# A change to a kernel

A Trainium2 kernel in raw Bass. Each change is traced through the code before it is run; then its result is given, and at the end why.

## The inputs

From the reference program:

~~~python
D_MODEL = 2048
BATCH = 1
SEQ = 256
DEPTH = 1
N_BRANCH = 4
BRANCH_W = 1024
POOL_W = BRANCH_W
POOL_WINDOWS = (2, 4, 8, 16)
POOL_GROUPS = len(POOL_WINDOWS)
POOL_GW = POOL_W // POOL_GROUPS
SGU_W = BRANCH_W
SGU_HEADS = 8
SGU_HD = SGU_W // SGU_HEADS
CHUNK = 128
N_Q_HEADS = 16
N_KV_HEADS = 2
Q_PER_KV = N_Q_HEADS // N_KV_HEADS
HEAD_DIM = 64
ATTN_W = N_Q_HEADS * HEAD_DIM
KV_W = N_KV_HEADS * HEAD_DIM
WINDOW = 128
BLOCK = 128
NUM_BUCKETS = 32
MAX_DISTANCE = 128
CONV_W = BRANCH_W
CONV_K = 31
ALPHA = (2 * DEPTH) ** 0.25
BETA = (8 * DEPTH) ** -0.25
LN_EPS = 1e-5
IN_SPLITS = (POOL_W, POOL_W,
             SGU_W, SGU_W, SGU_W,
             ATTN_W, KV_W, KV_W, ATTN_W,
             2 * CONV_W, CONV_W,
             N_BRANCH * D_MODEL)
D_IN = sum(IN_SPLITS)
SPLIT_POINTS = [int(p) for p in np.cumsum(IN_SPLITS)[:-1]]
MEM_LEN = 256
EPS = 1e-6
NEG = -1e30
BIG = 1e30
NSA_HEADS = 8
NSA_KV_HEADS = 2
NSA_GROUP = NSA_HEADS // NSA_KV_HEADS
NSA_DK = 128
def setup_inputs(seed=0):
    out = dict(first_inputs(seed))
    for name, value in second_inputs(seed + 1).items():
        if name != "x":
            out[name + "_2"] = value
    return out
def setup_inputs(seed=0):
    import zlib
    import numpy as np
    out = dict(_drawn_inputs(seed))
    spreads = {}
    factors = {'pool_scale': 5.426,
     'sgu_ln_g': 8.0,
     'sgu_ln_b': 8.0,
     'sgu_b': 4.556,
     'attn_sinks': 8.0,
     'rel_bias': 4.983,
     'conv_b': 8.0,
     'conv_ln_g': 6.306,
     'conv_ln_b': 6.868,
     'g_q_2': 3.012,
     'g_kc_2': 7.906,
     'g_ks_2': 5.666,
     'g_kw_2': 5.455,
     'b_gk_2': 3.682,
     'g_gla_out_2': 3.175,
     'g_cross_2': 8.0,
     'g_mem_2': 8.0,
     'g_cq_2': 8.0,
     'g_ck_2': 8.0,
     'g_ffn_2': 8.0}
    for name, (base, spread) in spreads.items():
        noise = np.random.default_rng([zlib.crc32(name.encode()), seed]).standard_normal(out[name].shape)
        drawn = base * np.exp(spread * noise) if base else spread * noise
        out[name] = jnp.asarray(drawn.astype(out[name].dtype))
    for name, factor in factors.items():
        out[name] = (out[name] * factor).astype(out[name].dtype)
    return out
~~~

## The kernel

This version passes the check below. Parts that the changes do not touch are left out, as marked.

~~~python
import math
from contextlib import ExitStack
import concourse.bass as bass
import numpy as np
from concourse import mybir
F32 = mybir.dt.float32
F32R = mybir.dt.float32r
ALU = mybir.AluOpType
ACT = mybir.ActivationFunctionType
AX = mybir.AxisListType.X
P = 128
NT = 2
D = 2048
KB = 1024
NR = 5
NH = 4
ALPHA = 2.0 ** 0.25
LN_EPS = 1e-5
RMS_EPS = 1e-6
BRANCH = 1024
NEG = -1e30
AHEAD = 4.0
COLS = [range(0, 4), range(4, 9), range(9, 16)]
SLOPES = [2.0 ** -(h + 1) for h in range(8)]
def offsets(sizes):
    at, out = 0, {}
    for name, n in sizes:
        out[name] = (at, at + n)
        at += n
    return out, at
PP, PP_N = offsets([("conv_w", 248), ("conv_b", 8), ("sgu_b", 8), ("g_mix", 16), ("g_mem", 16), ("g_cross", 16),
                    ("g_ffn", 16), ("pool_scale", 8), ("g_q", 1), ("g_kc", 1), ("g_ks", 1), ("g_kw", 1), ("g_cq", 1),
                    ("g_ck", 1), ("g_nsa", 1), ("g_gla", 2), ("pe_k", 32), ("pe_v", 32), ("sinks", 16),
                    ("b_gate", 24)])
CC, CC_N = offsets([("ident", 128), ("upper", 256), ("sel", 144), ("diag", 128), ("anyvis", 2), ("cmp", 240),
                    ("dist", 256), ("fold", 30)])
S1 = dict(kv=(6144, 6400), q0=(5120, 5632), q1=(5632, 6144), cg0=(6400, 6912), cg1=(6912, 7424),
          dg0=(8448, 8960), dv0=(7424, 7936), dg1=(8960, 9472), dv1=(7936, 8448), dd0=(9472, 9984),
          dd1=(9984, 10496), v0=(3072, 3584), v1=(3584, 4096), u0=(2048, 2560), u1=(2560, 3072),
          bg0=(4096, 4608), bg1=(4608, 5120), a0=(0, 512), a1=(512, 1024), ag0=(1024, 1536), ag1=(1536, 2048))
for _i in range(4):
    for _n in range(4):
        S1[f"g{_i}{_n}"] = (10496 + _i * D + _n * 512, 10496 + _i * D + _n * 512 + 512)
S2 = dict(ql=(2584, 3096), kl=(3096, 3608), vl0=(3608, 4120), vl1=(4120, 4632), rl0=(4648, 5160), rl1=(5160, 5672),
          q0=(0, 512), q1=(512, 1024), kcvc=(1024, 1536), ksvs=(1536, 2048), kwvw=(2048, 2560))
class Count:
    def __init__(self, sem):
        self.sem, self.value, self.when = sem, 0, {}
def due(tok):
    if tok is None:
        return 0.0
    if isinstance(tok, list):
        return max([due(x) for x in tok] + [0.0])
    return tok[0].when.get(tok[1], 0.0)
def elements(pattern):
    n = 1
    for _, size in pattern.ap[1:]:
        n *= size
    return n
def estimate(made, kind):
    done = made.ins
    n = max([elements(done.outs[0])] + [elements(x) for x in done.ins[:1]])
    if kind == "dve":
        return 0.16 + n / 960
    if kind == "act":
        return 0.2 + n / 1200
    n = elements(done.outs[0])
    if done.is_transpose:
        return 0.109
    kind = done.ins[0].dtype
    if kind == F32R:
        return (n + 32) / 2400 if n > 96 else 0.213
    if kind == F32:
        return 2 * max(0.11, n / 1200)
    return 0.107 + n / 2400
class Lane:
    def __init__(self, engine, sem, kind):
        self.engine, self.count, self.waited = engine, Count(sem), {}
        self.now, self.kind = 0.0, kind
    def wait(self, *tokens):
        for tok in tokens:
            if tok is None:
                continue
            if isinstance(tok, list):
                self.wait(*tok)
                continue
            count, value = tok
            self.now = max(self.now, due(tok) + 0.1)
            if self.waited.get(count, 0) < value:
                self.waited[count] = value
                self.engine.wait_ge(count.sem, value)
    def do(self, fn, *tokens):
        self.wait(*tokens)
        self.count.value += 1
        made = fn(self.engine)
        self.now += estimate(made, self.kind)
        self.count.when[self.count.value] = self.now
        made.then_inc(self.count.sem, 1)
        return (self.count, self.count.value)
    def then(self, fn, *tokens):
        return self.do(fn, self.last(), *tokens)
    def silent(self, fn):
        self.now += estimate(fn(self.engine), self.kind)
    def last(self):
        return (self.count, self.count.value)
    def dma(self, out, in_, count, *tokens):
        self.wait(*tokens)
        count.value += 16
        self.engine.dma_start(out, in_).then_inc(count.sem, 16)
        return (count, count.value)
def build(nc, dr, out):
    ctx = ExitStack()
    with ctx:
        body(nc, dr, out, ctx)
def body(nc, dr, out, ctx):
    def sem(name):
        return ctx.enter_context(nc.semaphore(name))
# ... lines 118 to 121 left out
    def region(name, kib):
        where[name] = cursor[0]
        cursor[0] += int(kib * KB)
# ... lines 125 to 145 left out
    region("st", 0.875)
    assert cursor[0] <= end, (cursor[0], end)
    names = [0]
    def at(reg, shape, dt=F32, off=0, name=None):
        names[0] += 1
        return nc.alloc_sbuf_tensor_at(name or f"t{names[0]}_{reg}", [P] + list(shape), dt, offset=where[reg] + int(off))
    raw = at("raw", [NR, 1024])
    whi = at("whi", [NH, 1024], F32R)
    wlo = at("wlo", [NH, 1024], F32R)
    pp = at("pp", [PP_N])
    cc = at("cc", [CC_N])
    def par(name, a=0, b=None):
        lo, hi = PP[name]
        return pp[:, lo + a:(hi if b is None else lo + b)]
    def con(name, a=0, b=None):
        lo, hi = CC[name]
        return cc[:, lo + a:(hi if b is None else lo + b)]
    ident = con("ident")
    banks = [ctx.enter_context(nc.psum_tensor(f"ps{i}", [P, 512], F32)) for i in range(8)]
    V = Lane(nc.vector, sem("s_dve"), "dve")
    S = Lane(nc.scalar, sem("s_act"), "act")
    T = Lane(nc.tensor, sem("s_pe"), "pe")
    SP = Lane(nc.sync, sem("s_sp"), "sp")
    def ready(*toks):
        while max([due(x) for x in toks]) > T.now - 0.6:
            yield
    raw_landed = [Count(sem(f"s_raw{i}")) for i in range(NR)]
    n_loads = [0]
    def load(dst, src, *tokens):
        n_loads[0] += 1
        return SP.dma(dst, src, Count(sem(f"s_load{n_loads[0]}")), *tokens)
    bg_free = {b: None for b in (4, 5, 6, 7)}
    flags = {}
# ... lines 179 to 181 left out
        def __init__(self, pool, ring):
            self.pool, self.turn, self.tok = pool, 0, None
            self.lo, self.n, self.at = ring[0], ring[1], 0
        def start(self):
            self.tok = [V.last(), S.last(), T.last()]
        def bank(self):
            b = self.pool[self.turn % len(self.pool)]
            self.turn += 1
            T.wait(bg_free[b])
            return b
        def freed(self):
            return bg_free[self.pool[self.turn % len(self.pool)]]
        def stat(self, n):
            if self.at + n > self.n:
                self.at = 0
            a = self.lo + self.at
            self.at += n
            return st[:, a:a + n]
        def v(self, *fns, after=None, n=None):
            V.wait(self.tok, after)
            for fn in fns:
                tok = V.do(fn)
            self.tok = tok
            return tok
        def s(self, *fns, after=None, n=None):
            S.wait(self.tok, after)
            for fn in fns:
                tok = S.do(fn)
            self.tok = tok
            return tok
        def pe(self, fns, after=None):
            T.wait(self.tok, after)
            for fn in fns[:-1]:
                T.silent(fn)
            self.tok = T.do(fns[-1])
            return self.tok
    class Operand:
        def __init__(self, reg, kts, off=0):
            self.hi = at(reg, [kts, 256], F32R, off)
            self.lo = at(reg, [kts, 256], F32R, off + kts * 1024)
            self.ready = [None] * kts
    def split_into(op, kt, n, src, tok, scale=1.0, scales=None, behind=None):
        if scales is None:
            a = S.do(lambda e: e.activation(op.hi[:, kt:kt + n, :], src, ACT.Copy, scale=scale), tok, behind)
            b = V.do(lambda e: e.scalar_tensor_tensor(out=op.lo[:, kt:kt + n, :], in0=src, scalar=scale,
                                                      in1=op.hi[:, kt:kt + n, :].bitcast(F32), op0=ALU.mult,
                                                      op1=ALU.subtract), a, behind)
        else:
            for k in range(n):
                sc = scales(kt + k)
# ... lines 232 to 241 left out
    def turn_start(c, kt, src, tok):
        b = c.bank()
        ps = banks[b][:].rearrange("p (k n) -> p k n", k=2)
        T.wait(tok)
        for k in range(2):
            for t in range(NT):
                fn = lambda e, k=k, t=t: e.transpose(ps[:, k, t * P:(t + 1) * P], src(t, kt + k), ident)
                if k == 1 and t == 1:
                    got = T.do(fn)
                else:
                    T.silent(fn)
        return b, ps, got
    def turn_seq(c, op, kts, src, tok, scale=1.0, scales=None, behind=None):
        def finish():
            k0, b, ps, got = pend.pop()
            c.tok = bg_free[b] = split_into(op, k0, 2, ps, got, scale, scales, behind)
# ... lines 258 to 267 left out
    units, chunks = [], []
    def unit(name, w, n, kts, op, use, rows=None, need=(), k0=0, flip=False):
        u = dict(name=name, w=w, n=n, kts=kts, op=op, use=use, rows=rows, index=len(units),
                 need=need, k0=k0, flip=flip)
        per = w.shape[2]
        assert kts % per == 0 and per * n <= 1024, (name, kts, per, n)
        for c in range(kts // per):
            chunks.append((u, c, per))
        units.append(u)
# ... lines 277 to 281 left out
    def pump(most=10 ** 6):
        while sent[0] < min(most, len(chunks)) and (sent[0] < NR or sent[0] - NR in raw_free):
            d = sent[0]
            u, c, per = chunks[d]
            n = per * u["n"]
            tok = SP.dma(raw[:, d % NR, 0:n], u["w"][c].rearrange("p k n -> p (k n)"), raw_landed[d % NR],
                         raw_free.get(d - NR))
            ch_split[d] = ("raw", tok)
            sent[0] += 1
    hl = {"n": 0, "pe": {}}
    hl_slot = {}
    def split_chunk(d):
        u, c, per = chunks[d]
        tok = ch_split[d][1]
        if u["rows"] is not None:
            return
        n = per * u["n"]
        k = hl["n"]
        hl["n"] += 1
        hl_slot[d] = k
        free = hl["pe"].get(k - NH)
        s = k % NH
        a = S.do(lambda e: e.activation(whi[:, s, 0:n], raw[:, d % NR, 0:n], ACT.Copy), tok, free)
# ... lines 305 to 309 left out
    def pe_chunk(d):
# ... lines 311 to 313 left out
        first, last = c == 0, (c + 1) * per == u["kts"]
        if u["rows"] is not None:
            if first:
                T.wait(slot_free[i][0], slot_free[i][1])
            w = raw[:, d % NR, 0:per * n].rearrange("p (k n) -> p k n", n=n)
            for k in range(per):
# ... lines 320 to 322 left out
                if k == per - 1:
                    tok = T.do(fn)
                else:
                    T.silent(fn)
            raw_free[d] = tok
# ... lines 328 to 336 left out
            T.wait(op.ready[u["k0"] + c * per + k])
        toks = []
        if u["flip"]:
            T.wait(slot_free[i][0], slot_free[i][1])
            for k in range(per):
                at_ = slice(k * n, k * n + P)
                for j, (w, x) in enumerate(((whi, op.hi), (whi, op.lo), (wlo, op.hi))):
                    fn = lambda e, x=x, w=w, k=k, j=j, at_=at_: e.matmul(
                        banks[2 * i][:, 0:256], w[:, s, at_], x[:, k, :], start=(k == 0 and j == 0),
                        stop=(k == per - 1 and j == 2))
                    if k == per - 1 and j == 2:
                        tok = T.do(fn)
                    else:
                        T.silent(fn)
            step()
            hl["pe"][hl_slot[d]] = tok
            slot_free[i] = [u["use"](0, banks[2 * i], tok)] * 2
            flags[u["name"]] = True
            return
        for t in range(NT):
            if first:
                T.wait(slot_free[i][t])
            bk = banks[2 * i + t]
            for k in range(per):
                kt = c * per + k
                for j, (x, w) in enumerate(((op.hi, h), (op.lo, h), (op.hi, l))):
                    fn = lambda e, x=x, w=w, kt=kt, k=k, t=t, j=j, bk=bk: e.matmul(
                        bk[:, 0:n], x[:, u["k0"] + kt, t * P:(t + 1) * P], w[:, k, :],
                        start=(kt == 0 and j == 0), stop=(kt == u["kts"] - 1 and j == 2))
                    if k == per - 1 and j == 2:
                        toks.append(T.do(fn))
                    else:
                        T.silent(fn)
            if t == 0:
                step()
        hl["pe"][hl_slot[d]] = toks[1]
        if last:
            for t in range(NT):
                slot_free[i][t] = u["use"](t, banks[2 * i + t], toks[t])
            flags[u["name"]] = True
    def inverse_rms(c, x, scratch, r, r3, width, after=None):
        n = int(np.prod(x.shape[1:]))
        c.v(lambda e: e.tensor_tensor(scratch, x, x, ALU.mult), after=after, n=n)
        c.v(lambda e: e.tensor_reduce(r3, scratch, AX, ALU.add), n=n)
        c.v(lambda e: e.tensor_scalar(r, r, 1.0 / width, RMS_EPS, ALU.mult, ALU.add), n=8)
        c.s(lambda e: e.activation(r, r, ACT.Sqrt), n=1800)
        return c.v(lambda e: e.reciprocal(r, r), n=8)
    def norm(c, x, scratch, after=None, extra=None):
        rows, lead, width = x.shape[0], list(x.shape[1:-1]), x.shape[-1]
        n = int(np.prod(lead))
        r = c.stat(n)[0:rows, :]
        r3 = r if len(lead) == 1 else r.rearrange("p (a b) -> p a b", a=lead[0])
        inverse_rms(c, x, scratch, r, r3, width, after)
        c.v(lambda e: e.tensor_tensor(x, x, r3.unsqueeze(len(lead) + 1).to_broadcast([rows] + lead + [width]),
                                      ALU.mult), n=n * width)
        return c.tok
    def root(c, r, eps):
        c.v(lambda e: e.tensor_scalar(r, r, eps, None, ALU.add), n=8)
        c.s(lambda e: e.activation(r, r, ACT.Sqrt), n=1800)
        return c.v(lambda e: e.reciprocal(r, r), n=8)
    def turn_start_in_place(c, buf, col, tok):
        b = c.bank()
        T.wait(tok)
        for k in range(2):
            for t in range(NT):
                fn = lambda e, k=k, t=t: e.transpose(banks[b][:, k * 256 + t * P:k * 256 + (t + 1) * P],
                                                     buf[:, t, col + k * P:col + (k + 1) * P], ident)
                got = T.do(fn) if (k and t) else T.silent(fn)
        return b, got
    def turn_in_place(c, jobs):
        def finish():
            (buf, col, tok, scale, *other), b, got = pend.pop()
            dst = other[0] if other else buf[:, :, col:col + 256]
            src = banks[b][:].rearrange("p (k n) -> p k n", k=2)
            if scale is None:
                fn = lambda e: e.activation(dst, src, ACT.Copy)
            else:
                fn = lambda e: e.activation(dst, src, ACT.Copy, scale=scale)
            c.tok = bg_free[b] = S.do(fn, got)
        pend = []
        for job in jobs:
            if len(c.pool) == 1 and pend:
                finish()
            yield from ready(job[2], *[bg_free[b] for b in c.pool if len(c.pool) == 1])
            pend.insert(0, (job,) + turn_start_in_place(c, job[0], job[1], job[2]))
            if len(pend) > 1:
                finish()
            yield
        finish()
    def attend(c, nh, nk, scores, bias, L, PT, values, emit, factor=None, sinks=None, gate=(),
               rows=None):
        yield from ready(c.tok, c.freed())
        b = c.bank()
        c.pe([lambda e, h=h: e.matmul(banks[b][:, h * nk:(h + 1) * nk], scores(h)[0], scores(h)[1], start=True,
                                      stop=True) for h in range(nh)])
        yield
        L3 = L[:, 0:nh * nk].rearrange("p (h k) -> p h k", h=nh)
        src = banks[b][:, 0:nh * nk].rearrange("p (h k) -> p h k", h=nh)
        if bias is not None:
            bg_free[b] = c.v(*bias(src, L3))
            src = L3
        mx, nm, sm = c.stat(nh), c.stat(nh), c.stat(nh)
        c.v(lambda e: e.tensor_reduce(mx, src, AX, ALU.max), n=nh * nk)
        if sinks is not None:
            ex = c.stat(nh)
            c.v(lambda e: e.tensor_tensor(mx, mx, sinks, ALU.max), n=8)
            c.v(lambda e: e.tensor_tensor(ex, sinks, mx, ALU.subtract),
                lambda e: e.tensor_scalar(nm, mx, -1.0, None, ALU.mult), n=8)
        elif rows is not None:
            c.v(lambda e: e.scalar_tensor_tensor(out=nm, in0=mx, scalar=-1.0, in1=rows[0], op0=ALU.mult,
                                                 op1=ALU.mult), after=rows[1])
        else:
            c.v(lambda e: e.tensor_scalar(nm, mx, -1.0, None, ALU.mult), n=8)
        fns = [lambda e, h=h: e.activation(L3[:, h, :], src[:, h, :], ACT.Exp, bias=nm[:, h:h + 1],
                                           scale=rows[0][:, h:h + 1] if rows else 1.0,
                                           accum_out=sm[:, h:h + 1]) for h in range(nh)]
        if sinks is not None:
# ... lines 454 to 465 left out
        if sinks is not None:
            r = V.do(lambda e: e.tensor_tensor(sm, sm, ex, ALU.add), r)
        r = V.do(lambda e: e.reciprocal(sm, sm), r)
        if factor is not None:
            r = V.do(lambda e: e.tensor_tensor(sm, sm, factor, ALU.mult), r)
# ... lines 471 to 475 left out
        b = c.bank()
        w = values(0, 0).shape[-1]
        nkt = nk // P
        c.pe([lambda e, h=h, k=k: e.matmul(banks[b][:, h * w:(h + 1) * w], PT[:, (h * nkt + k) * P:(h * nkt + k + 1) * P],
# ... lines 480 to 507 left out
    py = at("H0", [NT, 1024])
# ... lines 509 to 511 left out
    G = at("W", [NT, 512])
    yc, yd = Operand("Y0a", 8), Operand("Y1a", 8)
    yb, ya = Operand("Y0a", 8), Operand("Y1a", 8)
    X = at("H0", [NT, D])
    mop = Operand("A", 16)
    def in1(name, use, need=()):
        lo, hi = S1[name]
        unit(name, dr["w_in"][name], hi - lo, 16, xop, use, need=need)
    def keep(dst, name, free=None):
        def use(t, ps, tok):
            d = dst(t)
            last_use[name] = S.do(lambda e: e.activation(d, ps[:, 0:d.shape[-1]], ACT.Copy), tok,
                                  last_use[free] if free else last_use["x_split"])
            return last_use[name]
        return use
    def keep_silu(dst, name, free=None):
        def use(t, ps, tok):
            d = dst(t)
            a = S.do(lambda e: e.activation(d, ps[:], ACT.Tanh, scale=0.5), tok,
                     last_use[free] if free else last_use["x_split"])
            last_use[name] = V.do(lambda e: e.scalar_tensor_tensor(out=d, in0=d, scalar=1.0, in1=ps[:], op0=ALU.add,
                                                                   op1=ALU.mult), a)
            return last_use[name]
        return use
    def halves_of(buf):
        return [lambda t, i=i: buf[:, t, i * 512:(i + 1) * 512] for i in range(2)]
# ... lines 538 to 542 left out
    def use_dg(i):
        def use(t, ps, tok):
            d = glu[:, t, i * 512:(i + 1) * 512]
            last_use[f"dg{i}{t}"] = S.do(lambda e: e.activation(d, ps[:], ACT.Tanh, scale=0.5), tok)
            return last_use[f"dg{i}{t}"]
        return use
    def use_dv(i):
        def use(t, ps, tok):
            d = glu[:, t, i * 512:(i + 1) * 512]
            r = V.do(lambda e: e.scalar_tensor_tensor(out=d, in0=d, scalar=1.0, in1=ps[:], op0=ALU.add,
                                                      op1=ALU.mult), tok, last_use[f"dg{i}{t}"])
            last_use[f"dv{i}"] = r
            return r
        return use
# ... lines 557 to 559 left out
    def branch_units(i, op, first):
        for n in range(4):
            def use_g(t, ps, tok):
                last_use[f"G{t}"] = S.do(lambda e: e.activation(G[:, t, :], ps[:], ACT.Tanh, scale=0.5), tok,
                                         last_use.get(f"G{t}"))
                return last_use[f"G{t}"]
            def use_b(t, ps, tok, n=n):
                m = merged[:, t, n * 512:(n + 1) * 512]
                d = m if first else G[:, t, :]
                r = V.do(lambda e: e.scalar_tensor_tensor(out=d, in0=G[:, t, :], scalar=1.0, in1=ps[:], op0=ALU.add,
                                                          op1=ALU.mult), tok, last_use[f"G{t}"])
                last_use[f"G{t}"] = r
                if not first:
                    last_use[f"G{t}"] = V.do(lambda e: e.tensor_tensor(m, m, G[:, t, :], ALU.add), r,
                                             last_use[f"m{n}"])
                last_use[f"m{n}"] = last_use[f"G{t}"]
                return r
# ... lines 577 to 588 left out
    for i, d in enumerate(halves_of(pa)):
        in1(f"a{i}", keep(d, f"a{i}", "conv"))
    for i, d in enumerate(halves_of(pg)):
        in1(f"ag{i}", keep_silu(d, f"ag{i}", "conv"))
    branch_units(1, yb, False)
    branch_units(0, ya, False)
    def use_out(n):
        def use(t, ps, tok):
            d = X[:, t, n * 512:(n + 1) * 512]
            r = V.do(lambda e: e.scalar_tensor_tensor(out=d, in0=d, scalar=ALPHA, in1=ps[:], op0=ALU.mult,
                                                      op1=ALU.add), tok, last_use["x"])
            last_use["wo"] = r
            return r
        return use
# ... lines 603 to 605 left out
    def until(*names_):
        while not all(flags.get(x) for x in names_):
            yield
    def bias_table():
# ... lines 610 to 649 left out
    def attention_part(c, parity):
        yield from until("attn_start", "B1")
        c.tok = last_use["attn_start"]
        L, PT = LP1[:, 2 * parity, :], LP1[:, 2 * parity + 1, :]
        p0 = 64 * parity
        for t in range(NT):
            nk = P * (t + 1)
            nh = 512 // nk
            for g0 in [8 * g + parity + 2 * i for g in range(2) for i in range(0, 4, nh)]:
                heads = slice(g0, g0 + 2 * nh - 1, 2)
                g = g0 // 8
                def bias(ps, L3):
                    V.wait(last_use["B1"])
                    return [lambda e: e.scalar_tensor_tensor(out=L3, in0=ps, scalar=0.125,
                                                             in1=B1[:, heads, nk - 1::-1], op0=ALU.mult,
                                                             op1=ALU.add)]
                def emit(i, ps, inv):
                    V.wait(last_use["cg1"])
                    h = g0 + 2 * i
                    o, z = q1s[:, t, h * 64:h * 64 + 64], cg[:, t, h * 64:h * 64 + 64]
                    return lambda e: e.scalar_tensor_tensor(out=o, in0=ps, scalar=inv, in1=z, op0=ALU.mult,
                                                            op1=ALU.mult)
                yield from attend(
                    c, nh, nk,
                    lambda i: (qT[p0:p0 + 64, (g0 + 2 * i) // 2, t * P:(t + 1) * P], kT[p0:p0 + 64, g, 0:nk]),
                    bias, L, PT, lambda i, k: kv[:, k, 128 + g * 64:192 + g * 64], emit,
                    sinks=par("sinks")[:, heads], gate=("cg0", "cg1"))
        last_use[f"attn{parity}"] = c.tok
        flags[f"attn{parity}"] = True
    def attention_end():
        yield from until("attn0", "attn1")
        c = C1
        c.pool = [4, 5]
        a = [last_use["attn0"], last_use["attn1"]]
        yield from turn_seq(c, yc, range(0, 8, 2), lambda t, k: q1s[:, t, k * P:(k + 1) * P], a, scale=0.5)
        last_use["attn"] = [V.last(), T.last(), S.last()]
        flags["attn"] = True
    def layer_norm_rows(c, x, t_rows):
# ... lines 688 to 696 left out
        for i in range(2):
            xx = x[:, :, i * 512:(i + 1) * 512]
            def row(j):
                return rows2[:, j, i * 512:(i + 1) * 512].unsqueeze(1).to_broadcast([P, NT, 512])
# ... lines 701 to 706 left out
            yield
    def conv():
        c = C3
        yield from until("dv0", "dv1", "B1")
# ... lines 711 to 713 left out
        for q in range(0, 8, 4):
            c.tok = gT
            for j in range(30, -1, -1):
                sh = 30 - j
                fns = []
                for kt in range(q, q + 4):
                    y = acc[:, kt, sh:256]
                    x = glu[:, kt % 2, (kt // 2) * 256:(kt // 2) * 256 + 256 - sh]
                    w = par("conv_w", kt * 31 + j, kt * 31 + j + 1)
                    if j == 30:
                        fns.append(lambda e, x=x, y=y, w=w: e.tensor_scalar(y, x, w, None, ALU.mult))
                    else:
                        fns.append(lambda e, x=x, y=y, w=w: e.scalar_tensor_tensor(out=y, in0=x, scalar=w, in1=y,
                                                                                   op0=ALU.mult, op1=ALU.add))
                c.v(*fns)
                yield 2 if "attn" in flags else 4
            a = c.v(*[lambda e, kt=kt: e.tensor_scalar(acc[:, kt, :], acc[:, kt, :], 0.5, par("conv_b", kt, kt + 1),
                                                       ALU.mult, ALU.add) for kt in range(q, q + 4)])
            yield
            for i in range(q // 2, q // 2 + 2):
# ... lines 734 to 736 left out
                for t in range(NT):
                    for k in range(2):
                        o = t * 256 + k * P
                        fn = lambda e, t=t, k=k, o=o: e.transpose(banks[b][:, o:o + P],
                                                                  acc[:, 2 * i + k, t * P:(t + 1) * P], ident)
                        got = T.do(fn) if (k and t) else T.silent(fn)
                yield
                bg_free[b] = S.do(lambda e: e.activation(glu[:, :, 256 * i:256 * i + 256],
                                                         banks[b][:].rearrange("p (t n) -> p t n", t=2), ACT.Copy),
                                  got)
        c.tok = bg_free[b]
# ... lines 748 to 758 left out
        yield from turn_seq(c, yd, range(0, 8, 2), lambda t, k: glu[:, t, k * P:(k + 1) * P], c.tok, scale=0.25)
        last_use["conv"] = [V.last(), T.last(), S.last()]
        flags["conv"] = True
    def sgu():
        c = C1
# ... lines 764 to 766 left out
        c.tok = last_use["v1"]
# ... lines 768 to 773 left out
        for t in range(NT):
            for g in range(2):
# ... lines 776 to 782 left out
                bg_free[b] = c.v(*[lambda e, h=4 * g + i, i=i: e.scalar_tensor_tensor(
                    out=su[:, t, h * P:(h + 1) * P], in0=banks[b][:, i * P:(i + 1) * P],
                    scalar=par("sgu_b", h, h + 1), in1=su[:, t, h * P:(h + 1) * P], op0=ALU.add, op1=ALU.mult)
                    for i in range(4)], after=last_use["u1"])
                yield
# ... lines 788 to 794 left out
    def pool():
        c = C2
        yield from until("conv", "sgu")
        t_pm = load(pm[:], dr["pool_mat"], last_use["sgu_rows"])
        t_pw = load(pw[:], dr["pool_w"], last_use["sgu"])
        yield from until("a0", "a1", "ag0", "ag1")
        c.pool = [4, 5, 6, 7]
        c.tok = last_use["sgu"]
        c.v(lambda e: e.tensor_scalar(par("pool_scale"), par("pool_scale"), 0.5, None, ALU.mult))
        s0 = c.tok
        for i in range(0, 8, 2):
# ... lines 806 to 837 left out
        yield from turn_seq(c, ya, range(0, 8, 2), lambda t, k: py[:, t, k * P:(k + 1) * P], c.tok,
                            scales=lambda k: par("pool_scale", k, k + 1), behind=[T.last()])
        last_use["pool"] = [V.last(), T.last(), S.last()]
        flags["pool"] = True
    def finish_one():
        c = C2
        yield from until("pool")
        last_use["x"] = load(X[:], dr["x"], last_use["pool"])
        yield from until("g03")
        free = T.last()
        for n in range(4):
            yield from until(f"b0{n}")
            yield from turn_seq(c, mop, [4 * n, 4 * n + 2], lambda t, k: merged[:, t, k * P:(k + 1) * P],
                                last_use[f"m{n}"], scale=0.5, behind=[free])
        flags["merged"] = True
# ... lines 853 to 863 left out
    CM, CL = Chain([6, 7], (0, 64)), Chain([4, 5, 6, 7], (64, 64))
    CG, CK, CA, CB = (Chain([4 + i], (32 * i, 32)) for i in range(4))
    def x_stats(c, n, after=None):
        c.v(*[lambda e, t=t: e.bn_stats(xst[:, t, n, :], X[:, t, n * 512:(n + 1) * 512]) for t in range(NT)],
            after=after)
    def x_mean_var(c):
        mv = c.stat(4).rearrange("p (t b) -> p t b", t=2)
        c.v(*[lambda e, t=t: e.bn_aggr(mv[:, t, :], xst[:, t, :, :].rearrange("p a b -> p (a b)"))
              for t in range(NT)])
        return mv
    def x_rms(c, col):
        mv = x_mean_var(c)
        r = keepers[:, col:col + 2]
        c.v(lambda e: e.tensor_tensor(r, mv[:, :, 0], mv[:, :, 0], ALU.mult))
        c.v(lambda e: e.tensor_tensor(r, r, mv[:, :, 1], ALU.add))
        return root(c, r, RMS_EPS)
    def mem_stats():
# ... lines 881 to 888 left out
        for k in range(0, 16, 2):
            split_into(memop, k, 2, memT32[:, k:k + 2, :], t_m, scales=lambda k: par("g_mem", k, k + 1),
                       behind=[c.tok] if k == 0 else None)
            yield
        mv = c.stat(4).rearrange("p (t b) -> p t b", t=2)
# ... lines 894 to 905 left out
        def use_mem(t, ps, tok, i=i):
            return S.do(lambda e: e.activation(ckv[i][:, t, :], ps[:], ACT.Copy, scale=keepers[:, t:t + 1]),
                        tok, last_use["rmem"])
        unit(nm_, dr["w_" + nm_], 512, 16, memop, use_mem, need=("mem",))
    def ln_one():
# ... lines 911 to 922 left out
        for n in range(4):
            x = X[:, :, n * 512:(n + 1) * 512]
            def row(i):
                return lnrow2[:, i, n * 512:(n + 1) * 512].unsqueeze(1).to_broadcast([P, NT, 512])
# ... lines 927 to 933 left out
            yield from turn_seq(c, hop, [4 * n, 4 * n + 2], lambda t, k: X[:, t, k * P:(k + 1) * P], a,
                                scales=lambda k: par("g_mix", k, k + 1), behind=[t_w])
        c.tok = b
        x_rms(c, 2)
# ... lines 938 to 947 left out
    def rscale(t):
        return keepers[:, 2 + t:3 + t]
    def keep2(dst, name):
        def use(t, ps, tok):
            d = dst(t)
            n = d.shape[-1]
            r = S.do(lambda e: e.activation(d, ps[:, 0:n], ACT.Copy, scale=rscale(t)), tok, last_use["rx"],
                     last_use["free2"])
            last_use[name] = r
            return r
        return use
    def in2(name, n, use):
        unit("2" + name, dr["w_in2"][name], n, 16, hop, use, need=("x1",))
# ... lines 961 to 964 left out
    def use_hid(which):
        def use(t, ps, tok):
            r = S.do(lambda e: e.activation(hid[:], ps[:, 0:256], ACT.Copy), tok, last_use["free2"],
                     last_use.get("hk"))
            last_use["hid" + which] = r
            flags["hid" + which] = True
            return r
        return use
    aT = at("Y0a", [256], off=4096)
    def use_ga(t, ps, tok):
        last_use["ga"] = S.do(lambda e: e.activation(aT[0:40, :], ps[0:40, 0:256], ACT.Copy), tok, last_use["free2"])
        return last_use["ga"]
    def use_rl(i):
        def use(t, ps, tok):
            d = rl[:, t, i * 512:(i + 1) * 512]
            a = S.do(lambda e: e.activation(d, ps[:], ACT.Tanh, scale=half_r[:, t:t + 1]), tok, last_use["rx"],
                     last_use["free2"])
            r = V.do(lambda e: e.scalar_tensor_tensor(out=d, in0=d, scalar=1.0, in1=ps[:], op0=ALU.add,
                                                      op1=ALU.mult), a)
            last_use[f"rl{i}"] = r
            return r
        return use
    units2 = dict(
# ... lines 988 to 998 left out
        rl1=lambda: in2("rl1", 512, use_rl(1)),
        ck1=lambda: unit("ck1", dr["w_ck1"], 256, 32, lambda l: kp[:, l, :], use_hid("k"), rows=32),
        cv1=lambda: unit("cv1", dr["w_cv1"], 256, 32, lambda l: kp[:, l, :], use_hid("v"), rows=32, need=("hk",)))
    for name in "ql ga kl q0 q1 ksvs kcvc vl0 vl1 ck1 kwvw rl0 rl1 cv1".split():
        units2[name]()
# ... lines 1004 to 1010 left out
    q12 = at("Y0b", [2, 256], off=4096)
    zer = at("Y0b", [384], mybir.dt.bfloat16, off=6144)
    kcT = at("Y0b", [2, 16], off=7680)
    hT = at("Y0b", [2, 30], off=7808)
# ... lines 1015 to 1018 left out
    def pair(buf, h, col=0):
        return buf[:, h % 2, col + (h // 2) * 256:col + (h // 2) * 256 + 256]
    def gla():
# ... lines 1022 to 1034 left out
        g = gw[:, :, 0:24]
        c.v(lambda e: e.tensor_tensor(g, g, par("b_gate").unsqueeze(1).to_broadcast([P, NT, 24]), ALU.add))
        c.s(lambda e: e.activation(g, g, ACT.Tanh, scale=0.5))
        c.v(lambda e: e.tensor_scalar(g, g, 1.0, 0.5, ALU.add, ALU.mult),
            lambda e: e.memset(zer[:], 0.0),
            lambda e: e.tensor_scalar(par("g_gla"), par("g_gla"), 0.5, None, ALU.mult))
        last_use["gates"] = c.tok
        flags["gates"] = True
# ... lines 1043 to 1090 left out
        def finish_head(h):
            c.tok = [out_tok[h], norm_tok[0]]
            norm_tok[0] = norm(c, vl[:, :, h * 256:(h + 1) * 256], gsq[:])
# ... lines 1094 to 1132 left out
        def weigh(h, j):
# ... lines 1134 to 1140 left out
            all_ = dflat[j][:, 0:o]
            c.tok = [behind_all, summed.get((h - 1, j))]
            c.v(*[lambda e, i=i, w=w: e.tensor_tensor(
                w, b3[:, :, i:16], b3[:, :, i:i + 1].to_broadcast([P, 16, 16 - i]), ALU.subtract)
# ... lines 1145 to 1152 left out
        def some():
            if ahead:
                kept = c.tok
                ahead.pop(0)()
                c.tok = kept
        def plan(h, behind):
            ahead.append(lambda: prelude(h, behind))
            for j in range(len(COLS)):
                ahead.append(lambda j=j: weigh(h, j))
        plan(0, behind_all)
        pv_tok = None
        for h in range(4):
# ... lines 1165 to 1173 left out
            for C, a_ in long_:
                for j0 in range(0, 64 * C, P):
                    n = min(P, 64 * C - j0)
                    o = C * 64 if j0 == 0 else 256 + C * 64 - P
                    fns.append(lambda e, a_=a_, j0=j0, n=n, o=o, C=C: e.matmul(
                        banks[b][0:n, o:o + 64], kpr[:, a_ + j0:a_ + j0 + n], q12[:, 0, 64 * C:64 * C + 64],
                        start=False, stop=False, skip_group_check=True))
            for C, s, a_ in short:
                n, p0, i0 = 16 * s, 64 * (C % 2), 64 * C + 16 * s
                o = i0 if C < 2 else 256 + i0 - P
                fns.append(lambda e, a_=a_, n=n, p0=p0, o=o, i0=i0: e.matmul(
                    banks[b][p0:p0 + n, o:o + 16], kpr[:, a_:a_ + n], q12[:, 1, i0:i0 + 16], start=False,
# ... lines 1186 to 1245 left out
        yield from turn_seq(c, oop, range(0, 8, 2), lambda t, k: vl[:, t, k * P:(k + 1) * P], c.tok,
                            scales=lambda k: par("g_gla", k % 2, k % 2 + 1), behind=[T.last()])
        norm(c, ckv[0][:].rearrange("p t (h d) -> p (t h) d", d=P), qlkl[:, 0, :].rearrange("p (h d) -> p h d", d=P))
        a = c.v(lambda e: e.tensor_scalar(par("g_cq"), par("g_cq"), P ** -0.5, None, ALU.mult))
        yield
        yield from turn_in_place(c, [(ckv[0], 0, a, par("g_ck")), (ckv[0], 256, a, par("g_ck"))])
        last_use["gla"] = c.tok
        flags["gla"] = True
    LP = at("Y1a", [4, 512])
# ... lines 1255 to 1258 left out
    def compress_operand(c, col, pe, after=None):
        fns = []
        for l1 in range(2):
            for h in range(2):
                s = kcvc[:, h, col:col + 256].rearrange("p (w l) -> p l w", l=16)[:, :, l1:l1 + 15]
                d = kp[:, 16 * l1:16 * l1 + 16, 15 * h:15 * h + 15]
                fns.append(lambda e, s=s, d=d, l1=l1: e.tensor_tensor(
                    d, s, pe[:, 16 * l1:16 * l1 + 16].unsqueeze(2).to_broadcast([P, 16, 15]), ALU.add))
        return c.v(*fns, after=after)
    def small_out(c, which, t_w2):
# ... lines 1269 to 1284 left out
        yield
        dst = kcn if which == "k" else vc
        bg_free[b] = c.v(lambda e: e.tensor_scalar(dst[0:15, :, :].rearrange("p h d -> p (h d)"),
                                                   banks[b][0:15, 0:256], 0.5, None, ALU.mult))
# ... lines 1289 to 1298 left out
        bg_free[b] = c.s(*[lambda e, h=h: e.activation(kcT[:, h, 0:15], banks[b][:, 16 * h:16 * h + 15], ACT.Copy,
                                                       scale=par("g_kc")) for h in range(2)])
    def compress():
        c = CK
# ... lines 1303 to 1307 left out
        c.v(lambda e: e.memset(kp[:, :, 30:32], 0.0))
        flags["kp_k"] = compress_operand(c, 0, par("pe_k"))
        yield
        yield from until("kp_kdone", "hidk")
        flags["kp_v"] = compress_operand(c, 256, par("pe_v"), after=flags["kp_kdone"])
        yield
        yield from small_out(c, "k", t_w2)
# ... lines 1315 to 1331 left out
        c.v(lambda e: e.tensor_reduce(sm, L3, AX, ALU.add))
        c.v(lambda e: e.reciprocal(sm, sm))
        c.v(lambda e: e.tensor_tensor(sm3, sm3, gw[:, :, 0:24:3], ALU.mult), after=last_use["gates"])
        c.v(lambda e: e.tensor_tensor(sm3, sm3, con("anyvis").unsqueeze(2).to_broadcast([P, 2, 8]), ALU.mult))
# ... lines 1336 to 1341 left out
        for g in range(4):
# ... lines 1343 to 1345 left out
            for i in range(4):
                fn = lambda e, i=i: e.transpose(banks[b][0:15, i * P:(i + 1) * P], L3[:, 4 * g + i, :], ident)
                got = T.do(fn) if i == 3 else T.silent(fn)
            turned[g] = bg_free[b] = S.do(lambda e: e.activation(LP[0:15, g, :], banks[b][0:15, :], ACT.Copy), got, a)
            yield
        for g in range(4):
# ... lines 1352 to 1354 left out
            for i in range(4):
                fn = lambda e, i=i: e.matmul(banks[b][:, i * P:(i + 1) * P], LP[0:15, g, i * P:(i + 1) * P],
                                             vc[0:15, g % 2, :], start=True, stop=True)
                got = T.do(fn) if i == 3 else T.silent(fn)
            o = o_nsa[:, g // 2, (g % 2) * 512:(g % 2) * 512 + 512]
            bg_free[b] = V.do(lambda e: e.tensor_tensor(o, o, banks[b][:], ALU.add), got, a)
            yield
        c.tok = bg_free[b]
        norm(c, o_nsa[:].rearrange("p t (h d) -> p (t h) d", d=P), LP3[:])
        yield from until("2rl1")
        yield from turn_seq(c, oop, range(8, 16, 2), lambda t, k: o_nsa[:, t, (k - 8) * P:(k - 7) * P], c.tok,
                            scales=lambda k: par("g_nsa"), behind=[T.last()])
    def nsa_prep():
        c = CA
        yield from until("2q0", "2q1")
        c.pool = [6]
        c.start()
        c.v(lambda e: e.tensor_scalar(par("g_q"), par("g_q"), P ** -0.5, None, ALU.mult))
        a = norm(c, nq[:].rearrange("p t (h d) -> p (t h) d", d=P), LP3[:])
        yield
        yield from turn_in_place(c, [(nq, 256 * i, a, par("g_q")) for i in range(4)])
        yield from keys_ready(c, "ksvs", ksvs, "g_ks")
        last_use["nsa_ready"] = c.tok
        flags["nsa_ready"] = True
    def keys_ready(c, nm, buf, gain):
        yield from until("2" + nm)
        x4 = buf[:, :, 0:256].rearrange("p t (h d) -> p t h d", d=P)
        a = norm(c, x4, LP3[:, 0:4, :].rearrange("p (t h) d -> p t h d", t=2), after=last_use[nm])
        yield
        yield from turn_in_place(c, [(buf, 0, a, par(gain))])
        flags[nm + "T"] = True
    def nsa_part(c, base):
# ... lines 1387 to 1389 left out
        c.tok = [last_use["nsa_ready"], last_use["gates"], last_use["y0a"]]
        L, PT = LP[:, base // 2, :], LP[:, base // 2 + 1, :]
# ... lines 1392 to 1400 left out
                def bias(ps, L3):
                    return [lambda e, i=i: e.scalar_tensor_tensor(
                        out=L3[:, i, :], in0=con("dist", 256 - nk, 256), scalar=SLOPES[g0 + i], in1=ps[:, i, :],
                        op0=ALU.mult, op1=ALU.add) for i in range(nh)]
                def emit(i, ps, inv):
                    o = o_nsa[:, t, (g0 + i) * P:(g0 + i + 1) * P]
                    if part == 0:
                        return lambda e: e.tensor_scalar(o, ps, inv, None, ALU.mult)
                    return lambda e: e.scalar_tensor_tensor(out=o, in0=ps, scalar=inv, in1=o, op0=ALU.mult,
                                                            op1=ALU.add)
# ... lines 1411 to 1416 left out
    def use_add(n):
        def use(t, ps, tok):
            d = X[:, t, n * 512:(n + 1) * 512]
            last_use["add"] = V.then(lambda e: e.tensor_tensor(d, d, ps[:], ALU.add), tok)
            return last_use["add"]
        return use
# ... lines 1423 to 1427 left out
    LX = at("Y0a", [8, 512])
# ... lines 1429 to 1433 left out
    def cross_in():
        c = CG
        yield from until("wp0", "gla")
        c.start()
        c.pool = [4, 5]
        free = c.tok
        for n in range(4):
            yield from until(f"wp{n}")
            yield from turn_seq(c, cop, [4 * n, 4 * n + 2], lambda t, k: X[:, t, k * P:(k + 1) * P],
                                last_use["add"], scales=lambda k: par("g_cross", k, k + 1), behind=free)
        flags["cross_in"] = True
    def cross_norm():
        c = CK
        yield from until("wp0")
        c.start()
        for n in range(4):
            yield from until(f"wp{n}")
            x_stats(c, n, after=last_use["add"])
        last_use["rx2"] = x_rms(c, 4)
        flags["x2"] = True
    def use_cq(t, ps, tok):
        last_use["cq"] = S.do(lambda e: e.activation(cqs[:, t, :], ps[:], ACT.Copy, scale=keepers[:, 4 + t:5 + t]), tok,
                              last_use["rx2"])
        return last_use["cq"]
    unit("cq", dr["w_cq"], 512, 16, cop, use_cq, need=("x2",))
    def cross_q():
        c = CG
        yield from until("cq", "cross_in")
        c.start()
        yield from turn_in_place(c, [(cqs, 0, last_use["cq"], par("g_cq"), cqT[:, :, 0:256]),
                                     (cqs, 256, last_use["cq"], par("g_cq"), cqT[:, :, 256:512])])
        flags["cqT"] = True
    def cross_rms():
        c = CK
        yield from until("cq")
        c.start()
        r = cqr[:]
        last_use["cqr"] = inverse_rms(c, cqs[:].rearrange("p t (h d) -> p (t h) d", d=P), csq[:], r, r, P)
        flags["cqr"] = True
    def cross(i):
# ... lines 1474 to 1478 left out
        def emit(h, ps, inv):
            o = co[:, t, (g0 + h) * P:(g0 + h + 1) * P]
            return lambda e: e.tensor_scalar(o, ps, inv, None, ALU.mult)
        yield from attend(c, 2, 256, lambda h: (pair(cqT, g0 + h)[:, t * P:(t + 1) * P], pair(ckv[0], g0 + h)), None,
                          LX[:, 2 * i, :], LX[:, 2 * i + 1, :], lambda h, k: ckv[1][:, k, (g0 + h) * P:(g0 + h + 1) * P],
                          emit, rows=(cqr[:, 4 * t + g0:4 * t + g0 + 2], last_use["cqr"]))
        flags[f"cross{i}"] = True
    def cross_out():
        c = CG
        yield from until("cross0", "cross1", "cross2", "cross3")
        c.pool = [4, 5, 6, 7]
        c.start()
        yield from turn_seq(c, coop, [0, 2], lambda t, k: co[:, t, k * P:(k + 1) * P], c.tok)
# ... lines 1492 to 1494 left out
    Z = Operand.__new__(Operand)
# ... lines 1496 to 1512 left out
    def ffn_norm():
        c = CK
        yield from until("wc0")
        c.start()
        for n in range(4):
            yield from until(f"wc{n}")
            x_stats(c, n, after=last_use["add"])
        x_rms(c, 6)
        r = keepers[:, 6:8]
        c.v(lambda e: e.tensor_scalar(half[:, 0:2], r, 0.5, None, ALU.mult))
        last_use["half"] = c.v(lambda e: e.tensor_tensor(half[:, 2:4], r, half[:, 0:2], ALU.mult))
        flags["x3"] = True
    def use_gate(n):
        def use(t, ps, tok):
            a = S.do(lambda e: e.activation(G[:, t, :], ps[:], ACT.Tanh, scale=half[:, t:t + 1]), tok,
                     last_use["half"], last_use[f"z{n - 1}"] if n else [V.last(), T.last()])
            return V.do(lambda e: e.scalar_tensor_tensor(out=G[:, t, :], in0=G[:, t, :], scalar=1.0, in1=ps[:],
                                                         op0=ALU.add, op1=ALU.mult), a)
        return use
    def use_up(n):
        def use(t, ps, tok):
            r = V.then(lambda e: e.scalar_tensor_tensor(out=G[:, t, :], in0=ps[:], scalar=half[:, 2 + t:3 + t],
                                                        in1=G[:, t, :], op0=ALU.mult, op1=ALU.mult), tok)
            last_use[f"up{n}"] = r
            return r
        return use
# ... lines 1539 to 1542 left out
    def use_final(n):
        def use(t, ps, tok):
            d = X[:, t, n * 512:(n + 1) * 512]
            r = V.then(lambda e: e.tensor_tensor(d, d, ps[:], ALU.add), tok)
            SP.dma(out[t * P:(t + 1) * P, n * 512:(n + 1) * 512], d, outs, r)
            return r
        return use
# ... lines 1550 to 1588 left out
        def ok():
            if (c + 1) * per == u["kts"] and not all(flags.get(x) for x in u["need"]):
                return False
            if u["rows"] is not None:
                return flags.get("kp_" + u["name"][1]) is not None
            return all(u["op"].ready[u["k0"] + k] is not None for k in range(c * per, (c + 1) * per))
# ... lines 1595 to 1619 left out
    def put(name, a):
        cc[:, CC[name][0]:CC[name][1]] = a
# ... lines 1622 to 1632 left out
        tok = i[:, None] + P * tt
# ... lines 1634 to 1658 left out
def kernel(**inputs):
# ... lines 1660 to 1664 left out
    def give(name, a):
        a = np.ascontiguousarray(a)
        arrays[name] = a
        return nc.dram_tensor(name, a.shape, mybir.dt.from_np(a.dtype), kind="ExternalInput").ap()
    def pack(name, blocks, per):
        flat, spans, off = [], [], 0
        for b in blocks:
            K, n = b.shape
            flat.append(b.reshape(K // P // per, per, P, n).transpose(0, 2, 1, 3).reshape(-1))
            spans.append((off, K // P // per, n))
            off += K * n
        ap = give(name, np.concatenate(flat))
        return [ap[o:o + c * P * per * n].rearrange("(c p k n) -> c p k n", p=P, k=per, n=n) for o, c, n in spans]
    def cols(w, width=512):
        return [w[:, a:a + width] for a in range(0, w.shape[1], width)]
# ... lines 1680 to 1703 left out
    def chan(v):
        return v.reshape(-1, P).T
    def rows(v, n=P):
        return np.broadcast_to(v[None], (n,) + v.shape)
    pp = {
# ... lines 1709 to 1735 left out
    dr["toep"] = nc.dram_tensor("toep", [16, 384], F32).ap()
    out = nc.dram_tensor("out", [256, D], F32, kind="ExternalOutput").ap()
# ... lines 1738 to 1741 left out
~~~

## The check

Each version is built for the chip and then run in the instruction-level simulator with its race detector on. The run must end, and the outputs must be finite and agree with the reference within bounds. A version can fail by a data race, a semaphore race, a deadlock, NaN or inf, wrong values, a read of memory that it has not written, or a refusal by the build. The simulator fills memory that was never written with NaN and refuses most reads of bytes that still belong to an earlier tile.

## Change 1, to the kernel above

~~~diff
--- before.py
+++ after.py
@@ -5,6 +5,7 @@
 from concourse import mybir
 F32 = mybir.dt.float32
 F32R = mybir.dt.float32r
+I32 = mybir.dt.int32
 ALU = mybir.AluOpType
 ACT = mybir.ActivationFunctionType
 AX = mybir.AxisListType.X
@@ -20,6 +21,7 @@
 BRANCH = 1024
 NEG = -1e30
 AHEAD = 4.0
+GUESS = 1.835257741510155e-20
 COLS = [range(0, 4), range(4, 9), range(9, 16)]
 SLOPES = [2.0 ** -(h + 1) for h in range(8)]
 def offsets(sizes):
@@ -379,8 +381,7 @@
         c.v(lambda e: e.tensor_tensor(scratch, x, x, ALU.mult), after=after, n=n)
         c.v(lambda e: e.tensor_reduce(r3, scratch, AX, ALU.add), n=n)
         c.v(lambda e: e.tensor_scalar(r, r, 1.0 / width, RMS_EPS, ALU.mult, ALU.add), n=8)
-        c.s(lambda e: e.activation(r, r, ACT.Sqrt), n=1800)
-        return c.v(lambda e: e.reciprocal(r, r), n=8)
+        return inverse_root(c, r)
     def norm(c, x, scratch, after=None, extra=None):
         rows, lead, width = x.shape[0], list(x.shape[1:-1]), x.shape[-1]
         n = int(np.prod(lead))
@@ -392,8 +393,23 @@
         return c.tok
     def root(c, r, eps):
         c.v(lambda e: e.tensor_scalar(r, r, eps, None, ALU.add), n=8)
+        if flags.get("conv"):
+            return inverse_root(c, r)
         c.s(lambda e: e.activation(r, r, ACT.Sqrt), n=1800)
         return c.v(lambda e: e.reciprocal(r, r), n=8)
+    def inverse_root(c, r):
+        assert flags.get("conv")
+        rows, n = r.shape
+        y, q = par("conv_w", 0, n)[0:rows, :], par("conv_w", 16, 16 + n)[0:rows, :]
+        steps = [lambda e: e.tensor_scalar(y.bitcast(I32), r.bitcast(I32), 1, 0x7fffffff, ALU.logical_shift_right,
+                                           ALU.bitwise_xor),
+                 lambda e: e.tensor_scalar(y, y, GUESS, None, ALU.mult)]
+        for i in range(3):
+            steps += [lambda e: e.tensor_tensor(q, y, y, ALU.mult),
+                      lambda e: e.scalar_tensor_tensor(out=q, in0=q, scalar=-0.5, in1=r, op0=ALU.mult, op1=ALU.mult),
+                      lambda e, i=i: e.scalar_tensor_tensor(out=r if i == 2 else y, in0=q, scalar=1.5, in1=y,
+                                                            op0=ALU.add, op1=ALU.mult)]
+        return c.v(*steps)
     def turn_start_in_place(c, buf, col, tok):
         b = c.bank()
         T.wait(tok)
~~~

### Trace

1. Hunks in order.
   - `I32` is added, used for two bitcasts.
   - `GUESS = 1.835257741510155e-20` is added, an fp32 immediate.
   - `inverse_rms` loses its ScalarE `Sqrt` and VectorE `reciprocal` and returns `inverse_root(c, r)`.
   - `root` takes `inverse_root` when `flags.get("conv")` is set, else the old pair.
   - `inverse_root` is new: eleven VectorE instructions on `r`, `y` (columns 0..n-1 of `conv_w` in `pp`) and `q` (columns 16..16+n-1), all passed to one `c.v(*steps)`.
   - No PSUM bank, semaphore object or load changes.

2. Arithmetic of the guess. For positive `r`, bits shifted right by one and XORed with 0x7fffffff equal 0x7fffffff minus half the bits. For r = 1.0: 0x3f800000 >> 1 = 0x1fc00000, XOR gives 0x603fffff. As a float that is about 1.5 * 2^65 = 5.53e19. Times `GUESS` gives about 1.016, close to 1/sqrt(1). One round: q = -0.5 * 1.016^2 = -0.516, then (-0.516 + 1.5) * 1.016 = 0.9996. Three rounds converge to about fp32 precision. The last round writes `r if i == 2 else y`, with `i=i` bound, so `r` gets the result. The values are right if every step sees its predecessor's output.

3. Are the operands legal? Both ops of the first `tensor_scalar` are bitwise, on int32 in and out, so it runs as raw bits; the Trainium skill's page on DVE scalar operands and raw-bit mode says logical shifts and XOR are exact on the 32-bit lane and immediates are raw patterns there. How the builder encodes the immediate 0x7fffffff is not shown. The other steps are fp32 in SBUF, with both inputs of each two-input step starting at partition 0. Nothing printed refuses them.

4. Do `y` and `q` overlap or run past `conv_w`? `conv_w` has 248 columns. The widest printed call is `norm(c, nq...)` with lead 2*8 = 16, so n = 16: `y` is 0..15 and `q` is 16..31, adjacent without overlap. `cqr` has n = 8, from two tiles of four heads, and `keepers` columns have n = 2. `rows` follows `r.shape`, and `norm` cuts `r` with `[0:rows, :]`. Sizes are fine.

5. Are the filter weights still needed there? Conv reads `par("conv_w", kt * 31 + j, ...)`, so kt = 0 and 1 touch columns 0..31. `flags["conv"] = True` comes after both `q` passes, and `inverse_root` asserts it. An early `root` keeps the old path. The printed callers of `inverse_rms` work on second-block projections, cross queries and memory keys. Whether any omitted call comes before conv is not visible. The loss of the weights is harmless where the flag holds.

6. What orders the eleven steps? The deciding lines are in the chain:
   `def v(self, *fns, after=None, n=None):` then `V.wait(self.tok, after)` then `for fn in fns: tok = V.do(fn)`.
   `do` runs `self.wait(*tokens)`, and here `tokens` is empty. So a wait is placed before the first instruction only.
   Trace with V's counter at 500 on entry, `c.tok` = (V, 500) from the preceding `tensor_scalar`:
   - Before step 1: `wait_ge(s_dve, 500)`, if not already waited. Step 1 reads `r`, writes `y`, increments to 501.
   - Step 2: no wait. It reads `y` and writes `y`; increment to 502.
   - Step 3 (round 0): no wait. It reads `y`, writes `q`; 503.
   - Step 4: no wait. It reads `q` and `r`, writes `q`; 504.
   - Step 5: no wait. It reads `q` and `y`, writes `y`; 505.
   - Steps 6 to 8 (middle round) repeat this up to 508, again without waits.
   - Steps 9 to 11: 509 to 511; step 11 reads `q` just written by step 10 and writes `r`.
   The token returned is (V, 511), so the consumer of `r` is ordered behind step 11. Inside the group, each step depends on the one before it.

7. Is VectorE program order enough? The Trainium skill's VectorE page states that the DRAIN does not make a same-engine read-after-write safe, and reports stale reads on trn2 between two consecutive DVE ops without a semaphore. Steps 1 to 2, 2 to 3, 3 to 4 and so on are precisely that pattern: adjacent, on the same few columns. The held-instruction rule does not help, since every operand starts in quadrant 0 and the output quadrant does not change. Could the estimate in `Lane` or `V.waited` add a wait? `self.now` is only a Python clock, and `waited` is touched only inside `wait`. Neither emits anything.

8. Compare the multi-function calls around it. `x_mean_var` passes one `bn_aggr` per `t`, into separate slices. The conv group writes `acc[:, kt, sh:256]` for four different `kt`. The sinks pair writes `ex` and `nm`, both from `mx`. The members of these are independent. Dependent steps are split: `x_rms` makes two `c.v` calls on `r`, and the second waits on the first's token; `attend` passes `r` to each following `V.do`. The removed `Sqrt` and `reciprocal` likewise each carried a wait through `c.s` and `c.v`. The change drops those waits and puts none between its steps. This stays open as a fault: ten adjacent read-after-write pairs per call.

9. The shared scratch. `y` and `q` are one pair of ranges for all chains. Emission of one `c.v` is a single Python call, so two chains cannot interleave their steps. However, chain B's step 1 waits only on B's own token, so its write of `y` need not wait for chain A's step 11, which reads `y`. That is a second unordered reuse, dependent on emission order and weaker than step 8.

10. Weighing. Arithmetic, sizes and weight lifetime close; the immediate's encoding is unseen. The unordered pairs occur at every call of `inverse_root` whatever the schedule, with no wait instruction between writer and reader. Stale values could give wrong numbers or NaN later, but the race detector should meet the first pair, step 1's write of `y` against step 2's read, before any output comparison. The forecast is a data race on the `conv_w` scratch.

Verdict before the run: it fails with a data race (chance of passing: 5 in 100).

### Result

The version failed with a data race.

~~~text
RaceCondition: Single-core race (core 0)
READ(t4_pp_52) without proper synchronization with prior op WRITE(t4_pp_52) which is DVE instruction #960, but this READ is only synchronized with DVE instructions through #959.
Prior Instruction I-9650 : DVE TensorScalarPtr wait:S[s_dve]>=959 out=[dt.int32@t4_pp_52_set:[[449, 128], [1, 2]]] in=[dt.int32@t55_st_103_set:[[8, 128], [1, 2]], 1, 2147483647] op0=AluOpType.logical_shift_right reverse0=False op1=AluOpType.bitwise_xor reverse1=False apply_transpose=False is_tensor_scalar_addr=False is_scalar_tensor_tensor=False is_tensor_tensor_scan=False negate_second_output=False  update:S[s_dve]++1
Current Instruction I-9651 : DVE TensorScalarPtr out=[dt.float32@t4_pp_52_set:[[449, 128], [1, 2]]] in=[dt.float32@t4_pp_52_set:[[449, 128], [1, 2]], 0.00000000000000000001835257741510155] op0=AluOpType.mult reverse0=False op1=AluOpType.bypass reverse1=False apply_transpose=False is_tensor_scalar_addr=False is_scalar_tensor_tensor=False is_tensor_tensor_scan=False negate_second_output=False  update:S[s_dve]++1
~~~

## Trying a fix

Step 6 found this fault. DVE #960 is its step 1, writing `y` (columns 449 and 450 of `pp`) behind a wait for 959; I-9651 is step 2, with no wait. The repair must order each step behind its predecessor, and the first behind step 9's other chain.

~~~diff
--- before.py
+++ after.py
@@ -410,5 +410,7 @@
                       lambda e, i=i: e.scalar_tensor_tensor(out=r if i == 2 else y, in0=q, scalar=1.5, in1=y,
                                                             op0=ALU.add, op1=ALU.mult)]
-        return c.v(*steps)
+        for fn in steps:
+            c.v(fn, after=V.last())
+        return c.tok
     def turn_start_in_place(c, buf, col, tok):
         b = c.bank()
~~~

Each `c.v` now carries one function and waits for `V.last()`, so all ten internal dependences are covered and the first write of `y` follows every earlier VectorE use of the scratch. The waits name only increments already emitted on VectorE, so no deadlock arises. No memory is added. Open risks are the XOR immediate, which the message prints as 2147483647, and an ordering that the removed ScalarE `Sqrt` supplied to other accesses. Chance of passing: 84 in 100.

The patched version passed the check.

The pass confirms that a wait before each step closes the race and that the immediate builds; the patched version was not run on a chip. It cures the fault without extra order: `V.last()` already equals `c.tok`, so the "step 9's other chain" named in the try needed nothing. "columns 449 and 450" is false: 449 is the row length of `pp`, and the columns are 0 and 1. No other printed place shows the slip.

## Why change 1 failed

The deciding rule is in the Trainium skill's VectorE page: the DRAIN after an op does not make a same-engine read-after-write safe. A wait on the writer's increment does, and the race detector found none in front of I-9651. The same page says that one intervening DVE op or forced strict ordering also removed the stale reads it measured; here each step directly follows the one it reads. Before the change, `c.s` and `c.v` each waited on `self.tok`. A chip would be exposed too; the stale reads measured there were of a `[P,1]` scalar operand and a tile's tail, not of this int32-to-fp32 pair.

The trace in hindsight. The forecast was right, and step 6 decided it: "a wait is placed before the first instruction only".

Step 9 is false: "its write of `y` need not wait for chain A's step 11". Both callers emit a `tensor_scalar` through `c.v` directly before `inverse_root`, with no `yield`. Chain B's token is therefore a later value of the one `s_dve` counter than A's step 11, and step 1 waits for it, as the wait for 959 in front of #960 shows.

The doubt in step 3 about the immediate is settled for the build and simulator, since the same instruction passes in the patched version. Step 5's list of printed callers is incomplete: `norm` also runs on `o_nsa`, an attention output. This one and the left-out callers are covered by the assert, which held in both builds.

To carry over. When a replaced pair of waited calls becomes a list of dependent VectorE steps passed to one helper, check whether the helper waits before every step or only before the first; program order on that engine does not cover a read of the previous result.
